# A change to a kernel

A Trainium2 kernel in raw Bass. Each change is traced through the code before it is run; then its result is given, and at the end why.

## The inputs

From the reference program:

~~~python
D_MODEL = 1024
BATCH = 1
SEQ = 512
DEPTH = 2
DEC_BATCH = 1
DEC_SEQ = 32
PAST_LEN = 256
CHUNK = 64
PLE_DIM = 256
EPS = 1e-6
GM_CHUNK = 128
GM_GROUPS = 8
GM_DIM = D_MODEL
GM_GDIM = GM_DIM // GM_GROUPS
SSM_HEADS = 16
SSM_HEAD_DIM = 64
SSM_DIM = SSM_HEADS * SSM_HEAD_DIM
SSM_GROUPS = 2
SSM_STATE = 128
SSM_CONV = 4
SSM_CONV_DIM = SSM_DIM + 2 * SSM_GROUPS * SSM_STATE
RET_HEADS = 8
RET_DK = 128
RET_DV = 256
RET_QK = RET_HEADS * RET_DK
RET_V = RET_HEADS * RET_DV
ROPE_BASE = 10000.0
D_FF = 2816
FFN_CONV = 3
IN0 = 2 * GM_DIM + SSM_DIM + SSM_CONV_DIM + SSM_HEADS
MIX0 = GM_DIM + SSM_DIM
IN1 = 2 * RET_QK + 2 * RET_V
SPLIT0 = (GM_DIM, 2 * GM_DIM, 2 * GM_DIM + SSM_DIM, 2 * GM_DIM + SSM_DIM + SSM_CONV_DIM)
SPLIT1 = (RET_QK, 2 * RET_QK, 2 * RET_QK + RET_V)
kernel_name = 'chunk_causal_gmlp_ssd_retention_convffn_step'
~~~

The reference program's inputs, by name, type and shape:

~~~text
x_prompt: float32 [1, 512, 1024]
x_sample: float32 [1, 32, 1024]
state_ssm_conv: float32 [1, 3, 1536]
state_ssm: float32 [1, 16, 64, 128]
state_ret: float32 [1, 8, 128, 256]
state_ffn_conv: float32 [2, 1, 2, 2816]
p_prompt: float32 [2, 1, 512, 256]
p_sample: float32 [2, 1, 32, 256]
norm_mix: float32 [2, 1024]
norm_ffn: float32 [2, 1024]
norm_ple: float32 [2, 1024]
norm_final: float32 [1024]
l0_w_in: float32 [1024, 4624]
gm_v_gain: float32 [1024]
gm_w_s: float32 [8, 128, 128]
gm_b_s: float32 [8, 128]
ssm_conv_w: float32 [4, 1536]
ssm_conv_b: float32 [1536]
ssm_dt_bias: float32 [16]
ssm_a_log: float32 [16]
ssm_d: float32 [16]
ssm_norm: float32 [1024]
l0_w_out: float32 [2048, 1024]
l1_w_in: float32 [1024, 6144]
ret_norm: float32 [2048]
l1_w_out: float32 [2048, 1024]
ffn_w_gate: float32 [2, 1024, 2816]
ffn_w_up: float32 [2, 1024, 2816]
ffn_conv_w: float32 [2, 3, 2816]
ffn_conv_b: float32 [2, 2816]
ffn_w_down: float32 [2, 2816, 1024]
ple_w_gate: float32 [2, 1024, 1024]
ple_w_proj: float32 [2, 256, 1024]
~~~

## The kernel

This version passes the check below. Parts that the changes do not touch are left out, as marked.

~~~python
import numpy as np
P = 128
TP, TS = 512, 32
T = TP + TS
HALF = 256
D = 1024
KD = D // P
D_FF = 2816
FT = D_FF // P
FFN_PARTS = (8, 8, 6)
GROUPS = 8
SH, SP_, SN = 16, 64, 128
XBC = (SH * SP_ + 2 * 2 * SN) // P
RH, RDK, RDV = 8, 128, 256
PAST = 256
CH = 128
NC = TP // CH
# ... lines 18 to 30 left out
    for layer in range(2):
        if layer:
            t += [("heads_a", 30, 8, 1), ("ret_a", 8, 8, 1), ("heads_b", 18, 8, 1), ("ret_b", 8, 8, 1)]
        for part, n in enumerate(FFN_PARTS):
# ... lines 35 to 49 left out
class At:
    def __init__(self, c, k=0, i=None):
        self.c, self.k, self.i = c, k, i
    def __add__(self, n):
        return At(self.c + n, self.k, self.i)
    def __mul__(self, n):
        return At(self.c * n, self.k * n, self.i)
    def div(self, n):
        assert self.k % n == 0
        return At(self.c // n, self.k // n, self.i)
    def mod(self, n):
        assert self.k % n == 0
        return self.c % n
    @property
    def v(self):
        return self.c if self.i is None or not self.k else self.i * self.k + self.c
# ... lines 66 to 77 left out
def build(nc, A, O):
# ... lines 79 to 81 left out
    F = mybir.dt.float32
# ... lines 83 to 87 left out
    PH, NSLABS = phases()
    ORDER = [PH[t[0]] for t in phase_table()]
# ... lines 90 to 97 left out
    DT_GROUP = PH["v"].g0 + KD
    ctx = ExitStack()
    with ctx:
        def sb(name, cols, dt=F):
            return ctx.enter_context(nc.sbuf_tensor(name, [P, cols], dt))
        sems = {}
        def sem(name):
            if name not in sems:
                sems[name] = ctx.enter_context(nc.semaphore(name))
            return sems[name]
        x = sb("x", KD * T)
        op_hi, op_lo = [sb("op0_hi", KD * T, R)], [sb("op0_lo", KD * T, R)]
        early = nc.sbuf_base
        op_hi.append(sb("op1_hi", KD * T, R))
        op_lo.append(sb("op1_lo", KD * T, R))
        ARENA = 15200
        arena = sb("arena", ARENA)
        ssq = sb("ssq", T)
# ... lines 116 to 118 left out
        w_raw = sb("w_raw", RING * SLAB)
        w_hi = sb("w_hi", RING * SLAB, R)
        w_lo = sb("w_lo", RING * SLAB, R)
        vec = sb("vec", NVEC)
        rstd = sb("rstd", T)
        ident = sb("ident", P)
        ones = sb("ones", P)
# ... lines 126 to 132 stand in the diff
        head_rows = sb("head_rows", 3 * SH)
        a_row = sb("a_row", SH)
        conv_state = sb("conv_state", XBC * 3)
        conv_tail = sb("conv_tail", XBC * 6)
        w_dt = sb("w_dt", 8 * SH)
# ... lines 138 to 143 stand in the diff
            def take(self, n):
                v = arena[:, self.at:self.at + n]
                self.at += n
                assert self.at <= ARENA, self.at
                return v
        V_OVER = GROUPS * VT - KD * T
# ... lines 150 to 155 left out
        gain_rows = r.take(D)
# ... lines 157 to 162 left out
        w_spatial, bs_pad = r.take(D), r.take(D)
        dt_t = r.take(T)
        r = Region(temps)
        x_tok, xs, xsd, y_tok, mix = (r.take(n) for n in (D, D, D, D, 2 * 512))
        z_buf = arena[:, temps:temps + 2 * T]
        s_prompt, s_sample = r.take(D), r.take(D)
        (dt_b, da, cs, ecs, dte, etot, p_d) = (r.take(NP_) for _ in range(7))
        ms_v = ssq[:, 0:(NC + 1) * GROUPS]
        ya = sq
# ... lines 172 to 177 left out
        p_proj = r.take(KD * T)
        p_raw = p_proj[:, 0:2 * T]
# ... lines 180 to 182 left out
        dmat = r.take(RH * CH)
        qdec = r.take(RH * CH)
# ... lines 185 to 189 left out
        sc = r.take(NC * CH + TS)
# ... lines 191 to 196 left out
        Q = ctx.enter_context(nc.psum_tensor("Q", [P, 4, 512], F))
# ... lines 198 to 202 left out
        stored = sem("stored")
        def part(buf, n, lo, size, pitch=T):
            if isinstance(n, int):
                return buf[:, n * pitch + lo:n * pitch + lo + size]
            return buf[:, ds((n * pitch + lo).v, size)]
        def col(table, n):
            return vec[:, ds((n + VEC[table]).v, 1)] if not isinstance(n, int) else vec[:, VEC[table] + n:VEC[table] + n + 1]
# ... lines 210 to 213 left out
        def out_prompt(g, rows=P):
            q = g.mod(2)
            return proj[0:rows, 2 * q:2 * q + 2, 0:HALF]
        def out_sample(g, rows=P):
# ... lines 218 to 220 left out
        def nsem(kind):
            return sem("norm_" + kind)
        def ncount(name, kind, n):
            before = NORMS.index(name) * RISES[kind]
            return (n + before).v if isinstance(n, At) else n + before
# ... lines 226 to 246 left out
        def mean_square(pe, name, free=()):
            pe.wait_ge(nsem("ssq"), ncount(name, "ssq", KD))
            for s_, v_ in free:
                pe.wait_ge(s_, v_)
            nc.tensor.matmul(Q[:, 2, 0:HALF], ones[:, :], ssq[:, 0:HALF], start=True, stop=True)
            nc.tensor.matmul(Q[:, 3, 0:HALF + TS], ones[:, :], ssq[:, HALF:T], start=True, stop=True)\
                .then_inc(nsem("ms"), 1)
        def split_high(act, s):
# ... lines 255 to 258 left out
            nc.scalar.activation(w_hi[:, c:c + width], w_raw[:, c:c + width], ACT.Copy).then_inc(w_hi_done, 1)
# ... lines 260 to 266 left out
        def each_ahead(act, ph, body, per=4, peel=0):
            nxt = phase_of(ph.s0 + ph.slabs)
            if nxt is not None and nxt.width == ph.width:
# ... lines 270 to 274 left out
        def act_root(act, name):
            act.wait_ge(nsem("ms"), ncount(name, "ms", 1))
            nc.scalar.activation(rstd_root[:, 0:HALF], Q[:, 2, 0:HALF], ACT.Sqrt, bias=eps[:, 0:1], scale=1.0 / D)
            nc.scalar.activation(rstd_root[:, HALF:T], Q[:, 3, 0:HALF + TS], ACT.Sqrt, bias=eps[:, 0:1],
                                 scale=1.0 / D).then_inc(nsem("root"), 1)
        def dve_rstd(dve, name):
            dve.wait_ge(nsem("root"), ncount(name, "root", 1))
            nc.vector.reciprocal(rstd[:, :], rstd_root[:, :]).then_inc(nsem("rstd"), 1)
            dve.wait_ge(nsem("rstd"), ncount(name, "rstd", 1))
        def act_operand(act, name, n, src):
            gain, ops = NORM[name]
            nc.scalar.activation(part(op_hi[ops], n, 0, T), src, ACT.Copy, scale=col(gain, n))\
                .then_inc(nsem("hi"), 1)
            act_square(act, name, n, src)
        def act_square(act, name, n, src):
            q = n.mod(2)
            if n.k or n.c >= 2:
                act.wait_ge(nsem("ssq"), ncount(name, "ssq", n + -1))
            nc.scalar.activation(sq[:, q * T:(q + 1) * T], src, ACT.Square).then_inc(nsem("sq"), 1)
        def dve_operand(dve, name, n, src):
            gain, ops = NORM[name]
            dve.wait_ge(nsem("hi"), ncount(name, "hi", n + 1))
            nc.vector.scalar_tensor_tensor(out=part(op_lo[ops], n, 0, T), in0=src, scalar=col(gain, n),
                                           in1=part(op_hi[ops], n, 0, T), op0=ALU.mult, op1=ALU.subtract)\
                .then_inc(nsem("lo"), 1)
        def pool_squares(pool, name, before):
            if before:
                pool.wait_ge(nsem("ms"), ncount(before, "ms", 1))
            nc.gpsimd.memset(ssq[:, :], 0.0).then_inc(nsem("zero"), 1)
            pool.wait_ge(nsem("zero"), ncount(name, "zero", 1))
        def pool_square(pool, name, n):
            q = n.mod(2)
            pool.wait_ge(nsem("sq"), ncount(name, "sq", n + 1))
            if n.k or n.c >= 1:
                pool.wait_ge(nsem("ssq"), ncount(name, "ssq", n))
            nc.gpsimd.tensor_tensor(ssq[:, :], ssq[:, :], sq[:, q * T:(q + 1) * T], ALU.add)\
                .then_inc(nsem("ssq"), 1)
# ... lines 312 to 317 left out
        def low_ahead(pool, ph, n):
            s = n + (ph.s0 + RING)
            if n.k or s.c < NSLABS:
                split_low(pool, s)
        block = ctx.enter_context(nc.Block())
# ... lines 323 to 328 stand in the diff
        SSD_SLABS = ((1, None), (2, 3), (4, 5), (6, None), (7, None))
        LAYER = ("n_ffn0", "n_ffn1")
        PLE = ("n_ple0", "n_ple1")
        N_CONSTS = 7
        def heads(eng, head, between, drain=None):
# ... lines 334 to 343 left out
        def _(sp):
            def load(dst, src):
                sp.dma_start(dst, src).then_inc(consts_in, 16)
            def weights(name, done=0):
                ph = PH[name]
                def one(n):
                    s = n + ph.s0
                    slot = s.mod(RING)
                    if s.k or s.c >= RING:
                        sp.wait_ge(w_lo_done, (s + (1 - RING)).v)
                    src = A["w_" + ph.name][ds(n.v, 1), :, :] if n.k else A["w_" + ph.name][n.c:n.c + 1, :, :]
                    sp.dma_start(w_raw[:, slot * SLAB:slot * SLAB + ph.width],
                                 src.rearrange("a p w -> (a p) w")).then_inc(w_loaded[slot], 16)
# ... lines 357 to 359 left out
                else:
                    each(sp, ph.slabs, one)
            def store(dst, src):
                sp.dma_start(dst, src).then_inc(stored, 16)
            def first(n):
                sp.dma_start(w_raw[:, n * SLAB:(n + 1) * SLAB],
                             A["w_v"][n:n + 1, :, :].rearrange("a p w -> (a p) w")).then_inc(w_loaded[n], 16)
            first(0)
            sp.dma_start(vec[:, :], A["vec"]).then_inc(sem("vec_in"), 16)
            for k in range(1, KD, 2):
                sp.dma_start(x[:, k * T:(k + 1) * T], A["x"][:, k * T:(k + 1) * T]).then_inc(sem(f"x_in{k}"), 16)
            first(1)
            load(ones[:, :], A["ones"])
            load(ident[:, :], A["ident"])
            first(2)
            first(3)
            sp.dma_start(gain_rows, A["gain_rows"]).then_inc(sem("gain_in"), 16)
# ... lines 377 to 379 left out
            for dst, name in ((w_spatial, "w_spatial"), (bs_pad, "bs_pad")):
                sp.dma_start(dst, A[name]).then_inc(sem("gm_in"), 16)
            sp.dma_start(s_sample, A["ssm_state"]).then_inc(sem("s_in_loaded"), 16)
# ... lines 383 to 386 left out
            sp.wait_ge(sem("conv_tailed"), XBC)
            store(O["conv_tail"], conv_tail[:, :])
            sp.wait_ge(sem("s_new"), 4 * (NC + 1))
            store(O["ssm_prompt"], s_prompt)
            store(O["ssm_sample"], s_sample)
            for name in ("down00", "gu01"):
                weights(name)
            for layer in range(2):
# ... lines 395 to 400 left out
                    weights("down10")
                    weights("gu11")
                weights(f"down{layer}1")
                weights(f"gu{layer}2")
                weights(f"down{layer}2")
                weights(f"pp{layer}")
# ... lines 407 to 414 stand in the diff
        @block.gpsimd
        def _(pool):
            sub, mul = ALU.subtract, ALU.mult
            def phase(name, job=None, per=4):
                def one(n):
                    low_ahead(pool, PH[name], n)
                    if job:
                        job(n)
                each_ahead(pool, PH[name], one, per)
# ... lines 424 to 428 left out
            phase("v")
            phase("u")
            phase("xbc")
            low_ahead(pool, PH["outa"], At(0))
            def chunk(p, rows):
# ... lines 434 to 438 left out
                nc.gpsimd.tensor_tensor(three(y_tok, SH), three(x_tok, SH),
                                        head_rows[0:rows, 2 * SH:3 * SH].unsqueeze(2).broadcast_to([rows, SH, SP_]),
# ... lines 441 to 444 left out
                nc.gpsimd.tensor_tensor(three(xsd, SH), three(xs, SH),
                                        dte[0:rows, c * SH:(c + 1) * SH].unsqueeze(2).broadcast_to([rows, SH, SP_]),
                                        mul).then_inc(sem("xsd_done"), 1)
            for p in range(NC + 1):
                chunk(p, TS if p == 0 else CH)
                for n in SSD_SLABS[p]:
                    if n is not None:
                        low_ahead(pool, PH["outa"], At(n))
            pool_squares(pool, "n_yb", "n_in")
            phase("z", lambda n: pool_square(pool, "n_yb", n))
            pool_squares(pool, "n_ffn0", "n_yb")
            phase("outb", lambda n: pool_square(pool, "n_ffn0", n))
            for layer in range(2):
                if layer:
                    def head(name, h, h0):
                        for r_ in range(6):
                            n = (h + -h0) * 6 + r_
                            low_ahead(pool, PH[name], n)
# ... lines 463 to 466 left out
                    heads(pool, head, lambda: phase("ret_a"))
                    pool_squares(pool, "n_ffn1", "n_mix1")
                    phase("ret_b", lambda n: pool_square(pool, "n_ffn1", n))
                off = 0
                for part_, nt in enumerate(FFN_PARTS):
                    gu = PH[f"gu{layer}{part_}"]
                    def gated(n, off=off, gu=gu):
# ... lines 474 to 479 left out
                        nc.gpsimd.tensor_tensor(fsgr[:, q * T:(q + 1) * T], fsg[:, q * T:(q + 1) * T], rstd[:, :],
                                                mul).then_inc(sem("f_scaled"), 1)
                    phase(f"gu{layer}{part_}", gated)
                    if part_ == 2:
                        pool_squares(pool, PLE[layer], LAYER[layer])
                        phase(f"down{layer}2", lambda n: pool_square(pool, PLE[layer], n))
                    else:
                        phase(f"down{layer}{part_}")
                    off += nt
# ... lines 489 to 495 stand in the diff
                ins = nc.scalar.activation(dst, src, f, **kw)
                if signal:
                    ins.then_inc(sem(signal), 1)
                return ins
            def phase(name, job=None, per=4, peel=0):
                def one(n):
                    split_ahead(act, PH[name], n)
                    if job:
                        job(n)
                each_ahead(act, PH[name], one, per, peel)
# ... lines 506 to 515 left out
            for k in range(KD):
                act.wait_ge(sem(f"x_in{k}"), 16)
                run(part(op_hi[0], k, 0, T), part(x, k, 0, T), ACT.Copy, scale=col("mix0", k)).then_inc(nsem("hi"), 1)
# ... lines 519 to 525 left out
            run(w_dt_hi[:, :], w_dt[:, :], ACT.Copy, "wdt_hi")
            act.wait_ge(sem("eps_set"), 1)
            act_root(act, "n_in")
# ... lines 529 to 535 left out
            for n in range(KD):
                split_ahead(act, PH["v"], At(n))
                if n < 2:
                    act.wait_ge(sem("v_scaled"), n + 1)
                else:
                    act.wait_ge(tile_read, PH["v"].g0 + n + 1)
# ... lines 542 to 545 left out
            def ya_high(g):
                act.wait_ge(sem("gm_ya"), 2 * g + 2)
                run(part(op_hi[1], g, 0, T), ya[:, (g % 2) * T:(g % 2 + 1) * T], ACT.Copy, "gm_hi")
            for n in range(KD):
                split_ahead(act, PH["u"], At(n))
                if n == 0:
                    v_turn(KD - 1)
                act.wait_ge(tile_read, PH["u"].g0 + n + 1)
# ... lines 554 to 575 left out
            def conv_first(n):
# ... lines 577 to 579 left out
                act.wait_ge(tile_read, PH["xbc"].g0 + n + 1)
                run(conv[:, q * (T + 3):(q + 1) * (T + 3)], xpad[:, at:at + T + 3], ACT.Identity, "x_tap",
                    bias=col("ssm_b", n), scale=col("ssm_w", n))
# ... lines 583 to 601 left out
            def chunk(p, rows):
# ... lines 603 to 624 left out
                for half in range(2):
                    act.wait_ge(sem("y_turned"), 2 * p + half + 1)
                    dst = xbc[:, 4 * half * T:4 * (half + 1) * T].rearrange("p (f t) -> p f t", f=4)
                    src = four(Q[:, half, :])
# ... lines 629 to 631 left out
            def z_job(n):
                q = n.mod(2)
                act.wait_ge(tile_read, (n + (PH["z"].g0 + 1)).v)
# ... lines 635 to 645 left out
            for layer in range(2):
                if layer:
# ... lines 648 to 658 left out
                    def turn4(h):
                        act.wait_ge(sem("r_state"), (h * 5 + 5).v)
                        for name, src in (("ret_prompt", s_hist[:, (NC - 1) * RDV:]), ("ret_sample", s_out)):
                            dst = O[name][ds(h.v, 1), :, :].rearrange("a p e -> (a p) e") if h.k else O[name][h.c, :, :]
                            act.dma_start(dst, src).then_inc(sem("ret_stored"), 16)
# ... lines 664 to 704 left out
                    run(token[:, 1:2], eps[:, :], ACT.Copy, "ret_stored")
                    heads(act, head, lambda: phase("ret_a"), drain)
                    phase("ret_b", updated("n_ffn1", PH["ret_b"].g0))
                    act_root(act, "n_ffn1")
                off = 0
                for part_, nt in enumerate(FFN_PARTS):
                    gu = PH[f"gu{layer}{part_}"]
                    def gate_up(n, off=off, gu=gu):
                        t = n.div(2) + (off + layer * FT)
                        q = n.div(2).mod(2)
                        if n.mod(2) == 0:
# ... lines 716 to 719 left out
                            run(dst, tail[:, :, TS:TS + 2], ACT.Copy, "f_tailed")
# ... lines 721 to 726 left out
                        else:
                            act.wait_ge(tile_read, (n + (gu.g0 + 1)).v)
                            run(part(op_hi[HID[layer]], n.div(2), 0, T), hid[:, q * T:(q + 1) * T], ACT.Copy,
                                "f_hi")
                    phase(gu.name, gate_up, peel=0 if off or layer else 4)
                    if layer == 0 and part_ == 0:
                        act.wait_ge(stored, 16 * 3)
# ... lines 734 to 739 left out
                    if part_ == 2:
                        act.wait_ge(sem(f"p_in{layer}"), 16)
                        run(op_hi[HID[layer]][:, 6 * T:8 * T], p_raw, ACT.Copy, "p_hi")
                        down = PH[f"down{layer}2"]
                        phase(down.name, updated(PLE[layer], down.g0))
                    else:
                        phase(f"down{layer}{part_}")
                    off += nt
                phase(f"pp{layer}")
                act_root(act, PLE[layer])
                nxt = ("n_mix1", "n_out")[layer]
                def gate_job(n):
                    q = n.mod(2)
                    act.wait_ge(tile_read, (n + (PH[f"gate{layer}"].g0 + 1)).v)
                    gt = gate_t[:, q * T:(q + 1) * T]
                    run(gt, gt, ACT.Sigmoid, "g_sig")
                    act.wait_ge(sem("gate_added"), (n + (1 + layer * KD)).v)
# ... lines 757 to 765 stand in the diff
            def mm(out, w, o, start=True, stop=True):
                return nc.tensor.matmul(out, w, o, start=start, stop=stop)
            def phase(name, ops, ready=None, per=4, hook=None, k0=0, start=0):
                ph = PH[name]
                def one(n):
                    slab(pe, ph, n, ops, ready, k0)
                    if hook and not n.k and n.c == 0:
                        hook()
                each(pe, ph.slabs, one, per, peel=4 if hook else 0, least=2)
            def norm(name):
                def hook():
                    mean_square(pe, name)
                return hook
            def v_turn(g):
# ... lines 780 to 784 left out
                if g == 1:
                    pe.wait_ge(nsem("root"), ncount("n_in", "root", 1))
                v = v_buf[:, q * T:(q + 1) * T]
                for c in range(NC):
                    nc.tensor.transpose(Q[:, 2 * q, c * CH:(c + 1) * CH], v[:, c * CH:(c + 1) * CH], ident[:, :])
                nc.tensor.transpose(Q[0:TS, 2 * q + 1, 0:P], v[:, TP:T], ident[:, :]).then_inc(sem("v_turned"), 1)
            def first_slab():
                def one_pass(w, o, j, signal):
                    for k in range(KD):
                        if signal:
                            pe.wait_ge(signal, k + 1)
                        for half in range(2):
                            size = HALF if half == 0 else HALF + TS
                            at = k * T + half * HALF
                            last = mm(proj[:, half, 0:size], w[:, k * P:(k + 1) * P], o[:, at:at + size],
# ... lines 800 to 802 left out
                for _ in range(WARM):
                    mm(Q[:, 3, 0:HALF], rstd[:, 0:P], rstd[:, 0:HALF])
                pe.wait_ge(w_hi_done, 1)
                one_pass(w_hi, op_hi[0], 0, nsem("hi"))
                one_pass(w_hi, op_lo[0], 1, nsem("lo"))
                pe.wait_ge(w_lo_done, 1)
                one_pass(w_lo, op_hi[0], 2, None).then_inc(tile_done, 1)
            assert PH["v"].s0 == 0 and PH["v"].g0 == 0
            for n in range(KD):
                if n == 0:
                    first_slab()
                else:
                    slab(pe, PH["v"], At(n), 0)
                if n == 1:
                    pe.wait_ge(consts_in, 16 * N_CONSTS)
                    mean_square(pe, "n_in")
# ... lines 819 to 832 left out
            def spatial(g):
# ... lines 834 to 837 left out
                bias = bs_pad[:, g * P:(g + 1) * P]
# ... lines 839 to 846 left out
            for n in range(KD):
# ... lines 848 to 859 left out
                elif n == 3:
# ... lines 861 to 863 left out
                    mm(Q[:, 2, 128 + NC * SH:128 + NP_], ones[0:TS, :], da[0:TS, NC * SH:NP_]).then_inc(sem("cs_mm"), 1)
# ... lines 865 to 874 left out
            slab(pe, PH["outa"], At(0), 1, (sem("gm_lo"), 1))
            def chunk(p, rows):
# ... lines 877 to 896 left out
                def rows_of_cs(b):
# ... lines 898 to 901 left out
                    bank = 3 - b % 2
# ... lines 903 to 930 left out
                for g in range(2):
                    mm(Q[0:rows, 2 + g, :], cols(10 + g), state[:, g * 512:(g + 1) * 512]).then_inc(sem("y_off"), 1)
# ... lines 933 to 947 left out
            phase("outb", 1, (nsem("lo"), ncount("n_yb", "lo", 1)), hook=norm("n_yb"))
            for layer in range(2):
                if layer:
# ... lines 951 to 963 left out
                    def turn2(h):
                        pe.wait_ge(sem("r_scd"), (h * 5 + 5).v)
                        for c in range(NC):
                            t = slice(c * CH, (c + 1) * CH)
                            nc.tensor.transpose(Q[:, 0, t], v_t[:, t], ident[:, :])
                            nc.tensor.transpose(Q[:, 3, t], v_t[:, T + c * CH:T + (c + 1) * CH], ident[:, :])
                        for e in range(2):
                            last = nc.tensor.transpose(Q[0:TS, 1, e * P:(e + 1) * P], v_t[:, e * T + TP:(e + 1) * T],
                                                       ident[:, :])
                        last.then_inc(sem("r_vturn"), 1)
                    def turn3(h):
# ... lines 975 to 977 left out
                        for c in range(NC):
                            mm(Q[:, 2 + c // 2, (c % 2) * RDV:(c % 2 + 1) * RDV], k_tok[:, c * RDK:(c + 1) * RDK],
                               rv_tok[:, c * RDV:(c + 1) * RDV])
                        mm(Q[:, 1, 0:RDV], k_tok[0:TS, NC * RDK:], rv_tok[0:TS, NC * RDV:]).then_inc(sem("r_kv"), 1)
                    def turn4(h):
                        pe.wait_ge(sem("r_state"), (h * 5 + 5).v)
                        for c in range(NC):
                            out = Q[:, 2 * (c // 2), (c % 2) * RDV:(c % 2 + 1) * RDV]
                            mm(out, sc[:, c * CH:(c + 1) * CH], rv_tok[:, c * RDV:(c + 1) * RDV], stop=(c == 0))
                            if c:
                                mm(out, qd[:, c * CH:(c + 1) * CH], s_hist[:, (c - 1) * RDV:c * RDV], start=False)
                        out = Q[0:TS, 1, 0:RDV]
                        mm(out, sc[0:TS, TP:T], rv_tok[0:TS, NC * RDV:], stop=False)
                        mm(out, qd[:, TP:T], s_in, start=False).then_inc(sem("r_y"), 1)
                    def turn5(h):
                        pe.wait_ge(sem("r_norm"), (h * 16 + 16).v)
                        for e, bank in ((0, 3), (1, 0)):
                            for c in range(NC):
                                at = c * RDV + e * P
                                nc.tensor.transpose(Q[:, bank, c * CH:(c + 1) * CH], yn[:, at:at + P], ident[:, :])
                        for e in range(2):
                            at = NC * RDV + e * P
                            last = nc.tensor.transpose(Q[:, 1, e * TS:(e + 1) * TS], yn[0:TS, at:at + P],
                                                       ident[0:TS, 0:TS])
                        last.then_inc(sem("r_yturn"), 1)
                    turns = (turn1, turn2, turn3, turn4, turn5)
                    def head(name, h, h0):
                        n = (h + -h0) * 6
                        first = not h.k and h.c == 0
                        for r_ in range(6):
                            if not first and r_ < 5:
                                turns[r_](h + -1)
                            slab(pe, PH[name], n + r_, 1, (nsem("lo"), ncount("n_mix1", "lo", 1)) if first and r_ == 0 else None)
                            if first and r_ == 0:
                                mean_square(pe, "n_mix1")
# ... lines 1013 to 1015 left out
                    heads(pe, head, lambda: phase("ret_a", 0, (sem("r_mlo"), 1)), drain)
                    phase("ret_b", 0, (sem("r_mlo"), 9))
                off = 0
                for part_, nt in enumerate(FFN_PARTS):
                    if part_ == 0:
                        phase(f"gu{layer}0", 1 - HID[layer], (nsem("lo"), ncount(LAYER[layer], "lo", 1)), hook=norm(LAYER[layer]))
                    else:
                        phase(f"gu{layer}{part_}", 1 - HID[layer])
                    phase(f"down{layer}{part_}", HID[layer], (sem("f_lo"), layer * FT + off + 1))
                    off += nt
                pe.wait_ge(sem("p_lo"), layer + 1)
# ... lines 1027 to 1033 stand in the diff
            stt = nc.vector.scalar_tensor_tensor
            dve_rstd(dve, "n_mix1")
            nc.vector.memset(mv, 1.0)
            nc.vector.memset(token[:, 0:1], 0.0).then_inc(sem("r_mix"), 1)
            dve.wait_ge(sem("tables_in"), 16 * 6)
            def table(b, h):
                return b[:, ds((h * CH).v, CH)] if h.k else b[:, h.c * CH:(h.c + 1) * CH]
            def turn1(h):
                over = lambda b: b.unsqueeze(1).broadcast_to([P, NC, CH])
# ... lines 1043 to 1048 left out
                nc.vector.tensor_scalar(k_tok[0:TS, NC * RDK:], Q[0:TS, 1, P:2 * P], col("kdec_s", h)[0:TS, :], None,
# ... lines 1050 to 1053 left out
            def turn3(h):
# ... lines 1055 to 1057 left out
                for c in range(1, NC):
                    dve.wait_ge(sem("r_state"), (h * 5 + c).v)
                    stt(out=s_hist[:, c * RDV:(c + 1) * RDV], in0=s_hist[:, (c - 1) * RDV:c * RDV],
                        scalar=col("g_chunk", h), in1=Q[:, 2 + c // 2, (c % 2) * RDV:(c % 2 + 1) * RDV],
                        op0=mul, op1=add).then_inc(sem("r_state"), 1)
                dve.wait_ge(sem("s_in_ret"), (h * 16 + 16).v)
                stt(out=s_out, in0=s_in, scalar=col("g_sample", h), in1=Q[:, 1, 0:RDV], op0=mul, op1=add)\
                    .then_inc(sem("r_state"), 1)
            def turn4(h):
# ... lines 1067 to 1071 left out
                for c in range(NC + 1):
                    rows = CH if c < NC else TS
                    nc.vector.bn_stats(stats[0:rows, c * 6:(c + 1) * 6], y(c)).then_inc(sem("r_norm"), 1)
                dve.wait_ge(sem("r_norm"), (h * 16 + 5).v)
                nc.vector.memset(token[:, 0:1], 0.0)
                for c in range(NC + 1):
                    rows = CH if c < NC else TS
# ... lines 1079 to 1081 left out
                nc.vector.reciprocal(sd, sd).then_inc(sem("r_norm"), 1)
                dve.wait_ge(sem("r_norm"), (h * 16 + 11).v)
                for c in range(NC + 1):
                    rows = CH if c < NC else TS
                    nc.vector.tensor_scalar(yn[0:rows, c * RDV:(c + 1) * RDV], y(c), mv[0:rows, 2 * c:2 * c + 1],
                                            sd[0:rows, c:c + 1], sub, mul).then_inc(sem("r_norm"), 1)
            def turn5(h, tile):
                dve.wait_ge(sem("r_yturn"), (h + 1).v)
                dve.wait_ge(sem("r_silu"), (h * 2 + 2).v)
                for e, bank in ((0, 3), (1, 0)):
# ... lines 1092 to 1096 left out
                for e in range(2):
                    dve.wait_ge(sem("r_mhi"), (h * 2 + (e + 1)).v)
                    tt(part(op_lo[0], tile + e, 0, T), sq[:, e * T:(e + 1) * T], part(op_hi[0], tile + e, 0, T), sub)\
# ... lines 1100 to 1137 left out
        def _(dve):
            add, sub, mul = ALU.add, ALU.subtract, ALU.mult
            tt = nc.vector.tensor_tensor
            stt = nc.vector.scalar_tensor_tensor
            def scaled(g, dst, signal=None, rows=P, factor=None, f_at=0):
                by = rstd if factor is None else factor
# ... lines 1144 to 1146 left out
                    a.then_inc(sem(signal), 1)
                tt(dst(TP, TS), out_sample(g, rows), by[0:rows, f_at + TP:f_at + T], mul).then_inc(tile_read, 1)
            def add_to_x(g, n):
                dve.wait_ge(tile_done, (g + 1).v)
                tt(two(part(x, n, 0, TP)), out_prompt(g), two(part(x, n, 0, TP)), add)
                tt(part(x, n, TP, TS), out_sample(g), part(x, n, TP, TS), add).then_inc(tile_read, 1)
# ... lines 1153 to 1158 stand in the diff
                dve_operand(dve, "n_in", At(k), part(x, k, 0, T))
            def v_raw(n):
                dve.wait_ge(tile_done, n + 1)
                b = v_buf[:, n * T:(n + 1) * T]
                nc.vector.tensor_copy(two(b[:, 0:TP]), out_prompt(At(n)))
                nc.vector.tensor_copy(b[:, TP:T], out_sample(At(n))).then_inc(tile_read, 1)
            dve.wait_ge(nsem("zero"), 1)
            for k in range(KD):
                q = k % 2
                dve.wait_ge(nsem("sq"), k + 1)
                if k:
                    dve.wait_ge(nsem("ssq"), k)
                tt(ssq[:, :], ssq[:, :], sq[:, q * T:(q + 1) * T], add).then_inc(nsem("ssq"), 1)
            v_raw(0)
            v_raw(1)
            dve_rstd(dve, "n_in")
            for n in range(2):
                b = v_buf[:, n * T:(n + 1) * T]
                dve.wait_ge(tile_read, n + 1)
                tt(b, b, rstd[:, :], mul).then_inc(sem("v_scaled"), 1)
            def v_gain(g):
# ... lines 1180 to 1185 left out
                tt(four(v_tok[:, at:at + TP]), four(Q[:, 2 * q, :]), gain.unsqueeze(1).broadcast_to([P, NC, P]), mul)
# ... lines 1187 to 1208 left out
            spread = lambda row: row.unsqueeze(1).broadcast_to([P, NC + 1, SH])
# ... lines 1210 to 1258 left out
            for n in range(KD):
# ... lines 1260 to 1268 left out
                elif n == 1:
                    dt_bias()
                    dve.wait_ge(sem("gm_root"), 1)
                    nc.vector.reciprocal(ms_v, ms_v).then_inc(sem("gm_rms"), 1)
# ... lines 1273 to 1312 left out
            def chunk(p, rows):
# ... lines 1314 to 1334 left out
                def mixed(b):
# ... lines 1336 to 1339 left out
                    tt(m, m, cb.unsqueeze(1).broadcast_to([rows, 4, rows]), mul).then_inc(sem("mixed"), 1)
# ... lines 1341 to 1394 left out
            for layer in range(2):
# ... lines 1396 to 1403 left out
                for part_, nt in enumerate(FFN_PARTS):
                    gu = f"gu{layer}{part_}"
                    def gate_up(n, off=off, gu=gu):
                        t = n.div(2) + (off + layer * FT)
                        q = n.div(2).mod(2)
                        if n.mod(2) == 0:
# ... lines 1410 to 1419 left out
                            for tap in range(3):
                                dve.wait_ge(sem("f_steps"), (t * 5 + (2 + tap)).v)
                                src = gpad[:, at + tap:at + tap + T + 2]
                                w = col(f"fw{layer}", t + (tap - layer) * FT)
                                if tap == 0:
                                    dve.wait_ge(tile_read, (group(gu, n) + 1).v)
                                    ins = nc.vector.tensor_scalar(acc, src, w, col(f"fb{layer}", t + -layer * FT), mul, add)
                                else:
                                    ins = stt(out=acc, in0=src, scalar=w, in1=acc, op0=mul, op1=add)
                                ins.then_inc(sem("f_steps"), 1)
                        else:
# ... lines 1431 to 1434 left out
                            gate = fsgr[:, q * T:(q + 1) * T]
                            tt(two(h[:, 0:TP]), out_prompt(g_), two(gate[:, 0:TP]), mul)
                            tt(h[:, TP:T], out_sample(g_), gate[:, TP:T], mul).then_inc(tile_read, 1)
# ... lines 1438 to 1453 left out
                def pp_body(n):
                    for m in range(2):
                        g_ = n * 2 + (PH[f"pp{layer}"].g0 + m)
                        f = n * 2 + m
                        dve.wait_ge(tile_done, (g_ + 1).v)
                        nc.vector.tensor_copy(two(part(p_proj, f, 0, TP)), out_prompt(g_))
                        nc.vector.tensor_copy(part(p_proj, f, TP, TS), out_sample(g_)).then_inc(tile_read, 1)
                each(dve, 4, pp_body)
                dve_rstd(dve, PLE[layer])
                nxt = ("n_mix1", "n_out")[layer]
                def gate_body(n):
                    q = n.mod(2)
                    gt = gate_t[:, q * T:(q + 1) * T]
                    scaled(group(f"gate{layer}", n), lambda c, w: gt[:, c:c + w])
                    dve.wait_ge(sem("g_sig"), (n + (1 + layer * KD)).v)
                    tt(gt, gt, part(p_proj, n, 0, T), mul).then_inc(sem("g_mul"), 1)
                    dve.wait_ge(sem("g_mul"), (n + (1 + layer * KD)).v)
                    tt(part(x, n, 0, T), part(x, n, 0, T), gt, add).then_inc(sem("gate_added"), 1)
# ... lines 1472 to 1480 stand in the diff
    import concourse.mybir as mybir
    from concourse.bass_utils import run_bass_kernel_spmd
    a = {k: np.asarray(v) for k, v in inputs.items()}
    def tokens(prompt, sample):
        both = np.concatenate([prompt, sample], 0)
# ... lines 1486 to 1495 left out
    arrays["w_u"], arrays["w_v"] = slabs(w0[:, 0:D], 8), slabs(w0[:, D:2 * D], 8)
    arrays["w_z"] = slabs(w0[:, 2 * D:3 * D], 8)
    arrays["w_xbc"] = slabs(w0[:, 3 * D:3 * D + XBC * P], 8)
    arrays["w_dt"] = w0[:, 3 * D + XBC * P:].reshape(KD, P, SH).transpose(1, 0, 2).reshape(P, -1)
    arrays["w_outa"], arrays["w_outb"] = slabs(a["l0_w_out"][0:D], 8), slabs(a["l0_w_out"][D:], 8)
    q, k, v, g = (slabs(w, 8) for w in (w1[:, 0:D], w1[:, D:2 * D], w1[:, 2 * D:4 * D], w1[:, 4 * D:6 * D]))
# ... lines 1502 to 1504 left out
    arrays["w_ret_a"], arrays["w_ret_b"] = slabs(a["l1_w_out"][0:D], 8), slabs(a["l1_w_out"][D:], 8)
    for layer in range(2):
        off = 0
        for part, nt in enumerate(FFN_PARTS):
# ... lines 1509 to 1516 left out
    t = np.arange(CH)
# ... lines 1518 to 1522 left out
    arrays["qdec"] = np.broadcast_to(qdec, (P, RH * CH)).astype(f32)
# ... lines 1524 to 1528 left out
    scale = f32(RDK) ** f32(-0.5)
    arrays["cos_q"], arrays["sin_q"] = cos.astype(f32), sin.astype(f32)
    arrays["cos_k"], arrays["sin_k"] = (cos * scale).astype(f32), (sin * scale).astype(f32)
    arrays["ident"] = np.eye(P, dtype=f32)
    arrays["ones"] = np.ones((P, P), f32)
    arrays["tri"] = (t[:, None] <= t[None, :]).astype(f32)
    arrays["neg"] = np.where(t[:, None] <= t[None, :], 0.0, -3e38).astype(f32)
    kdec = np.exp(lg[None, :] * (CH - 1.0 - t)[:, None])
# ... lines 1537 to 1547 left out
    rows = np.concatenate([a["ssm_dt_bias"], a["ssm_a_log"], a["ssm_d"]])
# ... lines 1549 to 1560 left out
    A = {n: nc.dram_tensor("in_" + n, v.shape, mybir.dt.float32, kind="ExternalInput").ap() for n, v in arrays.items()}
    O = {n: nc.dram_tensor("out_" + n, s, mybir.dt.float32, kind="ExternalOutput").ap() for n, s in outs.items()}
# ... lines 1563 to 1572 left out
~~~

## The check

Each version is built for the chip and then run in the instruction-level simulator with its race detector on. The run must end, and the outputs must be finite and agree with the reference within bounds. A version can fail by a data race, a semaphore race, a deadlock, NaN or inf, wrong values, a read of memory that it has not written, or a refusal by the build. The simulator fills memory that was never written with NaN and refuses most reads of bytes that still belong to an earlier tile.

## Change 1, to the kernel above

~~~diff
--- before.py
+++ after.py
@@ -126,7 +126,8 @@
         tri = sb("tri", P)
         neg = sb("neg", P)
         sq = sb("sq", 2 * T)
-        eps = sb("eps", 1)
+        eps_pad = sb("eps", 2 * NC + 3)
+        eps = eps_pad[:, 0:1]
         token = sb("token", 2)
         ffn_state = sb("ffn_state", 2 * FT * 2)
         ffn_tail = sb("ffn_tail", 2 * FT * 4)
@@ -138,6 +139,7 @@
         w_dt_hi = sb("w_dt_hi", 8 * SH, R)
         w_dt_lo = sb("w_dt_lo", 8 * SH, R)
         rstd_root = sq[:, 0:T]
+        r_tok, zeros = eps_pad[:, 1:NC + 2], eps_pad[:, NC + 2:2 * NC + 3]
         class Region:
             def __init__(self, at=0):
                 self.at = at
@@ -323,6 +325,8 @@
         NORM = {"n_in": ("mix0", 0), "n_yb": ("ssm_norm", 1), "n_ffn0": ("ffn0", 0), "n_ple0": ("ple0", 0),
                 "n_mix1": ("mix1", 1), "n_ffn1": ("ffn1", 1), "n_ple1": ("ple1", 1)}
         HID = (1, 0)
+        Y_POOL = 3
+        Y_LATE = KD - Y_POOL
         U_FIRST = 4
         WARM = 8
         V_SCALED = {1: (0, 1, 2), 3: (3, 4, 5), 4: (6, 7)}
@@ -407,8 +411,8 @@
                 weights(f"gate{layer}")
             sp.wait_ge(sem("f_tailed"), 2 * FT)
             store(O["ffn_tail"], ffn_tail[:, :])
-            for k in range(KD):
-                sp.wait_ge(sem("y_out"), k + 1)
+            for k in range(Y_POOL, KD):
+                sp.wait_ge(sem("y_out"), k - Y_POOL + 1)
                 store(O["y"][:, k * T:(k + 1) * T], p_proj[:, k * T:(k + 1) * T])
             sp.wait_ge(stored, 16 * (4 + KD))
             sp.wait_ge(sem("gm_v_out"), 16)
@@ -489,7 +493,16 @@
                 phase(f"pp{layer}")
                 nxt = ("n_mix1", "n_out")[layer]
                 pool_squares(pool, nxt, PLE[layer])
-                phase(f"gate{layer}", lambda n: pool_square(pool, nxt, n))
+                if layer == 0:
+                    phase("gate0", lambda n: pool_square(pool, nxt, n))
+            for n in range(KD - 1):
+                low_ahead(pool, PH["gate1"], At(n))
+                pool_square(pool, "n_out", At(n))
+            pool.wait_ge(sem("x_scaled"), Y_POOL)
+            pool.wait_ge(sem("r_copied"), 1)
+            for k in range(Y_POOL):
+                nc.gpsimd.tensor_tensor(p_proj[:, k * T:(k + 1) * T], x[:, k * T:(k + 1) * T], rstd[:, :], mul)\
+                    .then_inc(sem("y_pool"), 1)
         @block.scalar
         def _(act):
             def run(dst, src, f, signal=None, **kw):
@@ -757,9 +770,24 @@
                     if layer == 0:
                         act_operand(act, nxt, n, part(x, n, 0, T))
                     else:
+                        if n.c == KD - 1:
+                            run(token[:, 1:2], eps[:, :], ACT.Sqrt)
                         act_square(act, nxt, n, part(x, n, 0, T))
+                        if n.c < Y_POOL:
+                            act.wait_ge(nsem("sq"), ncount(nxt, "sq", n + 1))
+                            xg = part(x, n, 0, T)
+                            run(xg, xg, ACT.Copy, "x_scaled", scale=col("final", n))
                 phase(f"gate{layer}", gate_job)
-                act_root(act, nxt)
+                if layer == 0:
+                    act_root(act, nxt)
+            act.wait_ge(nsem("ms"), ncount("n_out", "ms", 1))
+            nc.scalar.activation(r_tok, Q[:, 0, 0:NC + 1], ACT.Sqrt, bias=eps[:, 0:1], scale=1.0 / D)                .then_inc(nsem("root"), 1)
+            act.wait_ge(sem("r_spread"), 2)
+            run(rstd[:, 0:TP], Q[:, 3, :], ACT.Copy)
+            run(rstd[:, TP:T], Q[:, 0, 64:64 + TS], ACT.Copy, "r_copied")
+            for k in range(Y_POOL):
+                act.wait_ge(sem("y_pool"), k + 1)
+                act.dma_start(O["y"][:, k * T:(k + 1) * T], p_proj[:, k * T:(k + 1) * T]).then_inc(stored, 16)
             act.wait_ge(sem("ret_stored"), 1 + 32 * RH)
         @block.tensor
         def _(pe):
@@ -1027,7 +1055,24 @@
                 phase(f"pp{layer}", HID[layer], k0=6)
                 mean_square(pe, PLE[layer])
                 phase(f"gate{layer}", 1 - HID[layer], (nsem("lo"), ncount(PLE[layer], "lo", 1)))
-            mean_square(pe, "n_out")
+            def token_sums(src, at):
+                for c in range(NC + 1):
+                    rows = CH if c < NC else TS
+                    mm(Q[0:rows, 0, c:c + 1], src[:, at + c * CH:at + c * CH + rows], ones[:, 0:1], start=False,
+                       stop=False)
+            pe.wait_ge(nsem("ssq"), ncount("n_out", "ssq", KD - 1))
+            pe.wait_ge(sem("zeros_set"), 1)
+            mm(Q[:, 0, 0:NC + 1], ident[:, :], zeros, stop=False)
+            token_sums(ssq, 0)
+            pe.wait_ge(nsem("sq"), ncount("n_out", "sq", KD))
+            token_sums(sq, (KD - 1) % 2 * T)
+            mm(Q[:, 0, 0:NC + 1], ident[:, :], zeros, start=False).then_inc(nsem("ms"), 1)
+            pe.wait_ge(nsem("rstd"), ncount("n_out", "rstd", 1))
+            for bank, other in ((1, 2), (3, 0)):
+                for c in range(NC):
+                    mm(Q[:, bank, c * CH:(c + 1) * CH], r_tok[:, c:c + 1].broadcast_to([P, P]), ident[:, :])
+                mm(Q[:, other, 64:64 + TS], r_tok[0:TS, NC:NC + 1].broadcast_to([TS, P]), ident[0:TS, 0:TS])\
+                    .then_inc(sem("r_spread"), 1)
         def retention_dve(dve, scaled, add_to_x, group):
             add, sub, mul = ALU.add, ALU.subtract, ALU.mult
             tt = nc.vector.tensor_tensor
@@ -1153,6 +1198,7 @@
             def group(name, n):
                 return (At(n) if isinstance(n, int) else n) + PH[name].g0
             nc.vector.memset(rstd[:, :], 0.0).then_inc(sem("warm"), 1)
+            nc.vector.memset(zeros, 0.0).then_inc(sem("zeros_set"), 1)
             nc.vector.memset(eps[:, :], EPS).then_inc(sem("eps_set"), 1)
             dve.wait_ge(sem("vec_in"), 16)
             for k in range(KD):
@@ -1472,9 +1518,13 @@
                     if layer == 0:
                         dve_operand(dve, nxt, n, part(x, n, 0, T))
                 each(dve, KD, gate_body)
-            dve_rstd(dve, "n_out")
-            for k in range(KD):
-                stt(out=part(p_proj, k, 0, T), in0=part(x, k, 0, T), scalar=col("final", k), in1=rstd[:, :],
+            dve.wait_ge(nsem("root"), ncount("n_out", "root", 1))
+            nc.vector.reciprocal(r_tok, r_tok).then_inc(nsem("rstd"), 1)
+            dve.wait_ge(sem("r_spread"), 2)
+            for k in range(Y_POOL, KD):
+                stt(out=part(p_proj, k, TP, TS), in0=part(x, k, TP, TS), scalar=col("final", k), in1=Q[:, 2, 64:64 + TS],
+                    op0=mul, op1=mul)
+                stt(out=part(p_proj, k, 0, TP), in0=part(x, k, 0, TP), scalar=col("final", k), in1=Q[:, 1, :],
                     op0=mul, op1=mul).then_inc(sem("y_out"), 1)
 def kernel(**inputs):
     import concourse.bacc as bacc
~~~

### Trace

1. The hunks in order.
 - `eps` grows from 1 to 2*4+3 = 11 columns. Column 0 is eps, 1..5 are `r_tok`, 6..10 are `zeros`.
 - `Y_POOL` = 3 is added.
 - SP stores y tiles 3..7 only, waiting on `y_out` 1..5.
 - Pool takes gate1 as seven static trips, then multiplies x tiles 0..2 by `rstd` into `p_proj` (`x_scaled`, `r_copied`, `y_pool`).
 - ACT in gate1 scales x tiles 0..2 in place, makes `r_tok` from Q bank 0, copies Q banks 3 and 0 to `rstd`, and issues three y stores.
 - PE replaces `mean_square` by per-token sums in Q bank 0, then broadcasts into banks 1, 2, 3 and 0.
 - DVE sets `zeros`, inverts `r_tok`, and writes tiles 3..7 from banks 1 and 2.

2. Layout and first writers. `r_tok` is `eps_pad[:, 1:6]` and `zeros` is `eps_pad[:, 6:11]`; they do not overlap column 0. `zeros` is written by `memset(zeros, 0.0)` with `zeros_set`, and PE executes `wait_ge(sem("zeros_set"), 1)` before reading. `r_tok` is first written whole by the ACT Sqrt. Growth is 40 bytes per partition. NVEC and some allocations are left out, so the full total cannot be formed.

3. Do Pool's seven trips drop a weight split? `low_ahead` splits slab n + s0 + RING only if it is below NSLABS. Gate1 is the last phase and has 8 slabs, so trip 7 lands at or past NSLABS for any RING of at least 1. Nothing is lost. `pool_square` runs for n = 0..6 and leaves `ssq` at base+7, which PE's `ncount("n_out", "ssq", KD - 1)` requires. Only the eighth increment is gone, and its reader, `mean_square`, is gone too. ACT's square 7 waits for ssq n-1 = 6, which is reached.

4. Can `gate_job` use `n.c` as the tile number? In a loop, `n.k` would be nonzero, and `n.c < Y_POOL` could hold on a second trip, scaling x tiles 4..6 wrongly. The body of `each_ahead` is largely left out. `low_ahead` does narrow it: its guard is `if n.k or s.c < NSLABS`, so a looped n always splits. If gate1 looped over all eight slabs, the passing Pool code would have gone on to split slabs past NSLABS, whose loads never come. So the last RING slabs of gate1 must be static. SP's `first(0)` to `first(3)` point to RING = 4, leaving slabs 0..3 for at most one trip of `per=4`. There i is 0 and `n.c` equals the tile, looped or not. ACT uses the same `each_ahead`. Then n = 0, 1, 2 scale, n = 7 preloads Sqrt, and `x_scaled` reaches 3. This is an inference from printed lines, and some risk remains.

5. In-place scaling at n = 0. ACT waits `gate_added` base+1, so DVE's write of x tile 0 has landed. Square reads x, ACT waits `sq` base+1, then Copy overwrites x with x*final. DVE touches x tile 0 no more, since `gate_body` moves on and its final loop starts at 3. Pool reads after `x_scaled` 3. At n = 2 the pattern is the same, on tile 2.

6. Bank 0 sums. The first matmul, `ident` x `zeros` with start, clears bank 0's bits, writes zeros to columns 0..4 on 128 partitions and sets the bits. `token_sums(ssq, 0)` for c = 0 uses ssq[:, 0:128] as stationary and ones[:, 0:1] as moving, so out[token, 0] is the partition sum. For c = 3 it takes columns 384..511. For c = 4 it takes 512..543, rows 0..31, column 4. All use start=False onto set bits, so they add. The PSUM page of the Trainium skill gives exactly this accumulate rule. The second call reads `sq` at (7 % 2)*544 = 544, where square 7 was put, after `wait_ge(nsem("sq"), ...KD)`. The sum is tiles 0..6 plus 7. The last zero matmul closes and raises `ms`. Rows 32..127 of column 4 hold 0, so their root is finite.

7. Older users of Q's banks. PLE1's `mean_square` used banks 2 and 3, read by ACT's `act_root` before the gate squares. PE begins only after Pool's seven sums, which follow those squares. Retention reads lie further back on the same chains.

8. Root and reciprocal. ACT waits `ms`, reads bank 0, writes `r_tok`, raises `root`. DVE waits `root`, inverts in place, raises `rstd`. PE waits `rstd` before writing bank 0 columns 64..95, so ACT's read of bank 0 is over. `ms`, `root` and `rstd` each still rise once for `n_out`.

9. Broadcast. `r_tok[:, c:c+1].broadcast_to([P, P])` against `ident` gives out[m, n] = r_tok[n, c]. The sample form uses K = 32, M = 128, N = 32 and fits columns 64..95. All operands are fp32. Repeated start in banks 1 and 3 clears bits, not data, so earlier 128-column blocks survive. `r_spread` rises after bank 2 and after bank 0, and both readers wait for 2. DVE then reads only banks 1 and 2, ACT only 3 and 0. No bank is shared, and PE has finished.

10. Is overwriting `rstd` safe? ACT writes it after `r_spread` 2. DVE's last read is `scaled` of gate 7, before `gate_added` base+8, which ACT waited for in `gate_job`. Pool's old reads precede its squares. `r_copied` sits on the second copy; the PSUM page calls ScalarE's queue strict FIFO, and an engine-attached increment fires on completion. Pool waits for it.

11. `p_proj` writers. DVE's last read of tiles 0..7 precedes its `rstd` increment, hence `r_spread` and `r_copied`; Pool writing 0..2 is ordered. DVE writes 3..7 after `r_spread`. Each `scalar_tensor_tensor` has one PSUM input with x in SBUF, which is legal. Pool's operands are all in SBUF.

12. Stores. SP for k = 3 waits `y_out` 1, for k = 7 waits 5; five increments exist. ACT stores k = 0..2 after `y_pool` 1..3. `stored` receives 4 + 5 + 3 = 12 increments of 16, and SP's final wait is 16*12, met only by all. ACT's earlier wait for 48 precedes its own stores. No cycle appears: Pool waits on ACT's copies, which wait on PE and DVE only.

13. Values. Tiles 0..2 are (x*final)*r, tiles 3..7 are x*final*r, and r is 1/sqrt(sum/1024 + eps). The token[:, 1:2] preload reads an `eps` long since set and is signalled to nobody.

14. Weighing. No fault was followed to a failure. The riskiest new access is ACT's in-place write of x under `n.c < Y_POOL`, closed by the guard `if n.k or s.c < NSLABS`, which forces gate1's tail to be static. A small space risk and the unseen loop helper remain. The forecast is a pass.

Verdict before the run: it passes the check (chance of passing: 85 in 100).

### Result

The version passed the check. It also gave the right result on a Trainium2 chip.

## Why change 1 passed

A near version failed with a data race:

~~~text
PsumBankConflict: PSUM bank conflict (core 0): Activation READ(Q) and the earlier DVE READ(Q) both use PSUM bank 6, partitions 0-31, and nothing orders them: the earlier instruction is DVE instruction #1547 and engine Activation is only synchronized with DVE instructions through #1538.
[cut]
~~~

From that version to this one:

~~~diff
--- before.py
+++ after.py
@@ -785,5 +785,5 @@
             act.wait_ge(sem("r_spread"), 2)
             run(rstd[:, 0:TP], Q[:, 3, :], ACT.Copy)
-            run(rstd[:, TP:T], Q[:, 2, 64:64 + TS], ACT.Copy, "r_copied")
+            run(rstd[:, TP:T], Q[:, 0, 64:64 + TS], ACT.Copy, "r_copied")
             for k in range(Y_POOL):
                 act.wait_ge(sem("y_pool"), k + 1)
@@ -1069,8 +1069,8 @@
             mm(Q[:, 0, 0:NC + 1], ident[:, :], zeros, start=False).then_inc(nsem("ms"), 1)
             pe.wait_ge(nsem("rstd"), ncount("n_out", "rstd", 1))
-            for bank, at in ((1, 0), (3, 64)):
+            for bank, other in ((1, 2), (3, 0)):
                 for c in range(NC):
                     mm(Q[:, bank, c * CH:(c + 1) * CH], r_tok[:, c:c + 1].broadcast_to([P, P]), ident[:, :])
-                mm(Q[:, 2, at:at + TS], r_tok[0:TS, NC:NC + 1].broadcast_to([TS, P]), ident[0:TS, 0:TS])\
+                mm(Q[:, other, 64:64 + TS], r_tok[0:TS, NC:NC + 1].broadcast_to([TS, P]), ident[0:TS, 0:TS])\
                     .then_inc(sem("r_spread"), 1)
         def retention_dve(dve, scaled, add_to_x, group):
@@ -1523,5 +1523,5 @@
             dve.wait_ge(sem("r_spread"), 2)
             for k in range(Y_POOL, KD):
-                stt(out=part(p_proj, k, TP, TS), in0=part(x, k, TP, TS), scalar=col("final", k), in1=Q[:, 2, 0:TS],
+                stt(out=part(p_proj, k, TP, TS), in0=part(x, k, TP, TS), scalar=col("final", k), in1=Q[:, 2, 64:64 + TS],
                     op0=mul, op1=mul)
                 stt(out=part(p_proj, k, 0, TP), in0=part(x, k, 0, TP), scalar=col("final", k), in1=Q[:, 1, :],
~~~

The risk lay in the last read-out of PSUM, where ACT and DVE both wait only for `r_spread` to reach 2 and then run with nothing ordering one against the other. Their reads must therefore use different banks.

Here ACT copies `Q[:, 3, :]` and `Q[:, 0, 64:64 + TS]`, while DVE reads `Q[:, 1, :]` and `Q[:, 2, 64:64 + TS]`. The pairs in `for bank, other in ((1, 2), (3, 0))` keep the sets {3, 0} and {1, 2} apart. Reusing bank 0 is safe: ACT's root read of it ends before `root`, DVE waits for that, and PE writes it only after `rstd`.

The near version put both sample copies in `Q[:, 2]`, at columns 0 and 64. DVE read one and ACT the other. The message names that kind of pair, "Activation READ(Q) and the earlier DVE READ(Q)", in bank 6, which is likely `Q[:, 2]`, the only Q bank both engines read there. Disjoint columns did not help.

The deciding rule comes from the message and from the PSUM page of the Trainium skill: two engines may not touch one bank and quadrant at once, two reads included. The page measured such pairs raising a hardware error, with mostly wrong data for the readers; the near version on a chip is not run.

The trace in hindsight. Step 9 decided it: it listed the banks each reader uses and found none shared.

One step is false. Step 12 says ACT's copies "wait on PE and DVE only". They wait directly for PE's `r_spread`, and PE's chain also waits for Pool's seventh `ssq`. That increment stands earlier in Pool's own order, so there is still no cycle.

Step 4 rested on the left-out body of `each_ahead` and on a guess of RING = 4; step 3 took gate1's place as last phase, with 8 slabs, from a left-out table. Step 2 left the space total open. The result settles these doubts for this build: the space sufficed and the tile selection by `n.c` gave right values.

To carry over. When a change lets ScalarE and VectorE read PSUM after the same semaphore wait, list the banks of each side's reads, because two unordered reads of one bank and quadrant conflict even at disjoint columns.
